# A change to a kernel

A Trainium2 kernel in Tile. Each change is traced through the code before it is run; then its result is given, and at the end why.

## The inputs

From the reference program:

~~~python
D_MODEL = 1024
BATCH = 1
SEQ = 512
DEPTH = 2
GRID_W = 64
CTX_LEN = 256
N_BRANCH = 4
BRANCH_W = 512
RW_HEADS = 8
RW_HEAD = 64
RW_C = RW_HEADS * RW_HEAD
RW_DECAY_LORA = 64
RW_ICLR_LORA = 64
RW_GN_EPS = 64e-5
RW_SHIFT_W = 3 * RW_C + RW_DECAY_LORA + RW_ICLR_LORA
CONV_CH = 512
CONV_K = 31
CONV_LN_EPS = 1e-5
WA_HEADS = 8
WA_KV_HEADS = 2
WA_HEAD = 64
WA_GROUP = WA_HEADS // WA_KV_HEADS
WINDOW = 128
BLOCK = 128
WA_SCALE = WA_HEAD ** -0.5
MLA_HEADS = 8
MLA_Q_RANK = 256
MLA_KV_RANK = 128
MLA_NOPE = 64
MLA_ROPE = 32
MLA_V = 64
MLA_SCALE = (MLA_NOPE + MLA_ROPE) ** -0.5
ROPE_BASE = 10000.0
NORM_EPS = 1e-6
IN_SPLITS = (
    ("rw", RW_SHIFT_W),
    ("cv_glu", 2 * CONV_CH),
    ("wa_q", WA_HEADS * WA_HEAD),
    ("wa_k", WA_KV_HEADS * WA_HEAD),
    ("wa_v", WA_KV_HEADS * WA_HEAD),
    ("mla_dq", MLA_Q_RANK),
    ("mla_dkv", MLA_KV_RANK),
    ("mla_kr", MLA_ROPE),
    ("z", N_BRANCH * BRANCH_W),
    ("gate", N_BRANCH * D_MODEL),
)
~~~

The reference program's inputs, by name, type and shape:

~~~text
x: float32 [1, 512, 1024]
c: float32 [1, 1024]
ctx: float32 [1, 256, 1024]
c_ctx: float32 [1024]
norm_w: float32 [2, 1024]
ada_w: float32 [2, 1024, 3072]
ada_b: float32 [2, 3072]
w_in: float32 [2, 1024, 10016]
rwkv_mu: float32 [2, 1664]
rwkv_w0: float32 [2, 2, 512]
rwkv_w_up: float32 [2, 2, 64, 512]
rwkv_a0: float32 [2, 2, 512]
rwkv_a_up: float32 [2, 2, 64, 512]
rwkv_k_k: float32 [2, 512]
rwkv_k_a: float32 [2, 512]
rwkv_r_k: float32 [2, 8, 64]
rwkv_gn_w: float32 [2, 512]
rwkv_gn_b: float32 [2, 512]
conv_w: float32 [2, 31, 512]
conv_b: float32 [2, 512]
conv_ln_w: float32 [2, 512]
conv_ln_b: float32 [2, 512]
attn_sink: float32 [2, 8]
mla_q_norm: float32 [2, 256]
mla_q_up: float32 [2, 256, 768]
mla_kv_norm: float32 [2, 128]
mla_kv_up: float32 [2, 128, 1024]
w_branch: float32 [2, 4, 512, 1024]
w_out: float32 [2, 1024, 1024]
final_norm_w: float32 [1024]
~~~

## The kernel

This version passes the check below. Parts that the changes do not touch are left out, as marked.

~~~python
import math
from contextlib import ExitStack
import numpy as np
import concourse.bass as bass
import concourse.tile as tile
from concourse import mybir
F32 = mybir.dt.float32
F32R = mybir.dt.float32r
BF16 = mybir.dt.bfloat16
AF = mybir.ActivationFunctionType
ALU = mybir.AluOpType
AX = mybir.AxisListType
PSUM = bass.MemoryType.PSUM
DRAM = bass.MemoryType.DRAM
D = 1024
KT = 8
TC, TX = 256, 512
TT_ = TC + TX
NL = 2
SEG_C, SEG_X = (0, TC), (TC, TT_)
C0 = math.exp(-0.5)
NCH = TT_ // 64
NCC = TC // 64
GT, GC, NG = 256, 4, 3
TILES = {}
def _tile_columns():
    cols = []
    def add(name, lst):
        TILES[name] = len(cols)
        cols.append(list(lst) + [-1] * (128 - len(lst)))
# ... lines 31 to 62 left out
def branch_rows(b, i):
    if b == 2:
        return list(range(64 * i, 64 * i + 64)) + list(range(64 * (4 + i), 64 * (4 + i) + 64))
    return list(range(128 * i, 128 * i + 128))
COLS = _tile_columns()
NT = len(COLS)
PAR = {}
def _par_layout():
    off = 0
    for name, n in (("nw", 8), ("adab", 24), ("mu", 13), ("w0", 8), ("a0", 8), ("kk", 4), ("ka", 4),
                    ("rk", 4), ("gnw", 4), ("gnb", 4), ("cb", 4), ("clw", 4), ("clb", 4), ("qn", 2),
                    ("kvn", 1), ("sink", 8), ("cw", 124), ("fnw", 8)):
        PAR[name] = (off, n)
        off += n
    return off
NPAR = _par_layout()
CST = {}
def _constants():
# ... lines 81 to 83 left out
    def add(name, a):
        nonlocal off
        CST[name] = (off, a.shape[1])
        parts.append(a.astype(f))
        off += a.shape[1]
# ... lines 89 to 92 left out
    add("mask", np.tile(np.concatenate([strict, incl], 1), (2, 1)))
    add("blk", np.kron(np.eye(2), np.ones((64, 64))))
    add("ones", np.ones((128, 128)))
    add("eye2", np.tile(np.eye(64), (2, 1)))
    add("scan", np.tile((np.arange(GT) % 64 != 0).astype(f)[None], (128, 1)))
    add("sel", (np.arange(128)[:, None] % 32 == np.arange(2)[None, :]).astype(f))
    return np.concatenate(parts, 1)
CONST = _constants()
NCONST = CONST.shape[1]
def _rope_tables():
# ... lines 103 to 105 left out
    def tab(q4):
        freqs = (np.float32(10000.0) ** (-np.arange(q4, dtype=f) / f(q4))).astype(f)
        cos, sin = np.zeros((4 * q4, TX), f), np.zeros((4 * q4, TX), f)
        for h in range(2):
            ang = pos[h][None, :] * freqs[:, None]
            for m in range(2):
                rows = slice(2 * q4 * h + q4 * m, 2 * q4 * h + q4 * (m + 1))
                cos[rows] = np.cos(ang)
                sin[rows] = np.sin(ang) * (-1 if m == 0 else 1)
        return cos, sin
# ... lines 116 to 125 left out
    return np.concatenate([np.tile(c, (2, 1)), np.tile(s, (2, 1)), m, rot, lo, hi], 1).astype(f)
ROPE = _rope_tables()
def pack(inp):
    f = np.float32
    A = {k: np.asarray(v) for k, v in inp.items()}
# ... lines 131 to 151 left out
    def put(name, a):
        o, n = PAR[name]
        par[:, :, o:o + n] = a.reshape(NL, n, 128).transpose(0, 2, 1)
# ... lines 155 to 169 left out
class Net:
    def __init__(self, es, tc, a, out, taps=None):
        self.es, self.tc, self.nc, self.a, self.out = es, tc, tc.nc, a, out
        self.taps = taps or {}
        self.uid = 0
        nc = self.nc
        self.cp = es.enter_context(tc.tile_pool(name="const", bufs=1))
        self.hp = es.enter_context(tc.tile_pool(name="hx", bufs=KT))
        self.wp = es.enter_context(tc.tile_pool(name="w", bufs=2))
        self.ps = es.enter_context(tc.tile_pool(name="ps", bufs=1, space=PSUM))
        self.dr = es.enter_context(tc.tile_pool(name="dr", bufs=1, space=DRAM))
        self.cst = self.cp.tile([128, NCONST], F32, name="cst")
        nc.sync.dma_start(self.cst, a["cst"])
    def n(self, s):
        self.uid += 1
        return f"{s}_{self.uid}"
    def c(self, name):
        o, n = CST[name]
        return self.cst[:, o:o + n]
    def pm(self, name, i=0, n=1):
        o, _ = PAR[name]
        return self.par[:, o + i:o + i + n]
    def pd(self, n=512):
        return self.ps.tile([128, n], F32, tag="d", name=self.n("d"), bufs=2)
    def psum(self, tag, shape, bufs):
        return self.pp.tile(shape, F32, tag=tag, name=self.n(tag), bufs=bufs)
    def pA(self, shape):
        return self.psum("A", shape, 3)
    def pB(self, shape):
        return self.psum("B", shape, 2)
    def pE(self, shape):
        return self.psum("E", shape, 1)
    def pS(self):
        return self.psum("S", [128, 1024], 2)
    def pT(self, shape):
        return self.psum("T", shape, 1)
    def tap(self, name, ap):
        if name in self.taps:
            self.nc.sync.dma_start(self.taps[name], ap)
    def split_w(self, src, n=1024):
        nc, tc = self.nc, self.tc
        out = []
        for o in range(0, n, 512):
            raw = self.wp.tile([128, 512], F32, tag="raw", name=self.n("raw"), bufs=3)
            hi = self.wp.tile([128, 512], F32R, tag="wh", name=self.n("wh"), bufs=3)
            lo = self.wp.tile([128, 512], F32R, tag="wl", name=self.n("wl"), bufs=3)
            with tc.high_priority(1000000):
                nc.sync.dma_start(raw, src[:, o:o + 512])
                nc.scalar.copy(hi, raw)
                nc.gpsimd.tensor_tensor(out=lo, in0=raw, in1=hi.bitcast(F32), op=ALU.subtract)
            out.append((hi, lo))
        return out
    def mm3(self, ps, wh, wl, xh, xl, first, last):
        mm = self.nc.tensor.matmul
        mm(ps, lhsT=wh, rhs=xh, start=first, stop=False)
        mm(ps, lhsT=wh, rhs=xl, start=False, stop=False)
        mm(ps, lhsT=wl, rhs=xh, start=False, stop=last)
    def dense(self, w, xs, segs):
        outs = []
        nk = len(xs)
        for s0, s1 in segs:
            ps = self.pd(s1 - s0)
            outs.append(ps)
            for h, (wh, wl) in enumerate(w):
                for i in range(4):
                    k, c = 4 * h + i, slice(128 * i, 128 * i + 128)
                    self.mm3(ps, wh[:, c], wl[:, c], xs[k][0][:, s0:s1], xs[k][1][:, s0:s1], k == 0, k == nk - 1)
        return outs
    def proj(self, l, name, segs):
        return self.dense(self.split_w(self.a["w_in"][l, TILES[name]]), self.hx, segs)
    def silu_c(self, xp):
        nc, cp = self.nc, self.cp
        cT = xp.tile([128, 16], F32, name="cT")
        nc.sync.dma_start(cT, self.a["cT"])
        th = xp.tile([128, 16], F32, name="cth")
        nc.scalar.activation(th, cT, AF.Tanh, scale=0.5)
        nc.vector.tensor_scalar(out=th, in0=th, scalar1=0.5, scalar2=0.5, op0=ALU.mult, op1=ALU.add)
        self.sc = cp.tile([128, KT, 32], F32, name="silc")
        nc.vector.memset(self.sc, 0.0)
        nc.vector.tensor_tensor(out=self.sc[:, :, 0:2], in0=cT.rearrange("p (k j) -> p k j", j=2),
                                in1=th.rearrange("p (k j) -> p k j", j=2), op=ALU.mult)
    def ada(self, pool, bufs, psum, l, fts, mod, par):
        nc = self.nc
        for ft in fts:
            bank = psum([128, 130])
            ps, pm = bank[:, :128], bank[:, 128:]
            for h in range(2):
                raw = pool.tile([128, 512], F32, tag="araw", name=self.n("ada"), bufs=bufs)
# ... lines 258 to 261 left out
            s = pool.tile([128, 128], F32, tag="adas", name=self.n("adas"), bufs=min(bufs, 2))
# ... lines 263 to 267 left out
    def ada_later(self, n=1):
        for _ in range(min(n, len(self.later))):
            self.ada(self.gp, 1, self.pT, *self.later.pop(0))
    def layer_params(self, l):
        nc, cp = self.nc, self.cp
        par = cp.tile([128, NPAR], F32, tag="par", name=f"par{l}", bufs=2)
        nc.sync.dma_start(par, self.a["par"][l])
        mod = cp.tile([128, 24, 2], F32, tag="mod", name=f"mod{l}", bufs=2)
        return par, mod
    def derived(self):
        nc = self.nc
        d = self.cp.tile([128, 64], F32, tag="dpar", name=self.n("dpar"), bufs=1)
        self.dp = {}
        off = 0
        for name, src, m, b in (("mu1", "mu", -1.0, 1.0), ("muh", "mu", 0.5, 0.0), ("w0h", "w0", 0.5, 0.0),
                                ("a0h", "a0", 0.5, 0.0), ("ka1", "ka", -0.5, 1.0), ("kah", "ka", 0.5, 0.0)):
            n = PAR[src][1]
            nc.vector.tensor_scalar(out=d[:, off:off + n], in0=self.pm(src, 0, n), scalar1=m, scalar2=b,
                                    op0=ALU.mult, op1=ALU.add)
            self.dp[name] = d[:, off:off + n]
            off += n
    def rstd(self, pool, sqs, scale, eps, segs, nm):
        nc = self.nc
        out = pool.tile([128, TT_], F32, tag="rstd", name=self.n(nm), bufs=1)
        for s0, s1 in segs:
            ps = self.pB([128, s1 - s0])
            for i, sq in enumerate(sqs):
                nc.tensor.matmul(ps, lhsT=self.c("ones"), rhs=sq[:, s0:s1], start=i == 0, stop=i == len(sqs) - 1)
            nc.vector.tensor_scalar(out=out[:, s0:s1], in0=ps, scalar1=scale, scalar2=eps, op0=ALU.mult, op1=ALU.add)
            nc.scalar.activation(out[:, s0:s1], out[:, s0:s1], AF.Sqrt)
            nc.vector.reciprocal(out[:, s0:s1], out[:, s0:s1])
        return out
    def norm_mod(self, l, xt):
        nc, tc = self.nc, self.tc
        with tc.tile_pool(name=f"nm{l}", bufs=2, reuse_waits="tile") as pool:
            A = self.cp.tile([128, KT, 2], F32, tag="modA", name=self.n("modA"), bufs=1)
            sqs = []
            for k in range(KT):
                sq = pool.tile([128, TT_], F32, tag="sq", name=self.n("sq"), bufs=2)
# ... lines 307 to 310 left out
            for k in range(KT):
                nc.vector.scalar_tensor_tensor(out=A[:, k], in0=self.mod[:, 8 + k, :], scalar=1.0,
                                               in1=self.pm("nw", k, 1).to_broadcast([128, 2]), op0=ALU.add, op1=ALU.mult)
                hi = self.hp.tile([128, TT_], F32R, tag="hxh", name=self.n("hxh"))
                lo = self.hp.tile([128, TT_], F32R, tag="hxl", name=self.n("hxl"))
                t = pool.tile([128, TT_], F32, tag="hxt", name=self.n("hxt"), bufs=3)
# ... lines 317 to 324 left out
    def shift_mix(self, rp, pss, segs, m, o):
        nc = self.nc
        for ps, (s0, s1) in zip(pss, segs):
            n = s1 - s0
            f = rp.tile([128, TX + 2], F32, tag="f", name=self.n("f"), bufs=1)
            nc.gpsimd.memset(f[:, 0:n + 2:n + 1], 0.0)
            nc.scalar.copy(f[:, 1:1 + n], ps)
            nc.gpsimd.tensor_tensor(out=o[:, s0:s1], in0=f[:, 0:n], in1=f[:, 2:2 + n], op=ALU.add)
            nc.scalar.activation(f[:, 1:1 + n], f[:, 1:1 + n], AF.Identity, scale=self.dp["mu1"][:, m:m + 1])
            nc.vector.scalar_tensor_tensor(out=o[:, s0:s1], in0=o[:, s0:s1], scalar=self.dp["muh"][:, m:m + 1],
                                           in1=f[:, 1:1 + n], op0=ALU.mult, op1=ALU.add)
    def rwkv(self, l, rp):
# ... lines 337 to 339 left out
        wa = rp.tile([128, TT_], F32, tag="wa", name=self.n("wa"), bufs=1)
# ... lines 341 to 344 left out
        def fill(n):
            for _ in range(min(n, len(units))):
                units.pop(0)()
        self.rwkv_proj(l, rp, 0)
        st = self.rwkv_state(l, rp, 0)
# ... lines 350 to 376 left out
    def rwkv_proj(self, l, rp, p):
        nc = self.nc
        both = (SEG_C, SEG_X)
        for i, nm in ((1, "k"), (2, "v"), (0, "r")):
            segs = (SEG_X,) if self.last and nm == "r" else both
            t = rp.tile([128, TT_], F32, tag="stg", name=self.n("stg"), bufs=1)
            self.shift_mix(rp, self.proj(l, f"{nm}{p}", segs), segs, 4 * i + p, t)
            d = self.dr.tile([128, TT_], F32, tag=f"{nm}mix", name=self.n(f"{nm}mix"), bufs=4)
            self.rkv[nm, p] = d
            nc.sync.dma_start(d[:, segs[0][0]:TT_], t[:, segs[0][0]:TT_])
    def rwkv_state(self, l, rp, p):
        nc = self.nc
        st = {"p": p, "KB": {}, "KR": {}, "v2": {}, "M": None, "o": {}, "c": None}
        st["wup"] = rp.tile([128, 2, 128], F32, tag="wup", name=self.n("wup"), bufs=1)
        nc.sync.dma_start(st["wup"], self.a["w_up"][l].rearrange("p (d c) -> p d c", d=2)[:, :, 128 * p:128 * p + 128])
        st["Dl"] = rp.tile([128, 2, NCH], F32, tag="Dl", name=self.n("Dl"), bufs=2)
        st["bon"] = self.dr.tile([128, TT_], F32, tag="bon", name=self.n("bon"), bufs=2)
        return st
    def rwkv_prep(self, rp, g, wa, st):
        nc = self.nc
        p = st["p"]
        s0, s1 = GT * g, GT * g + GT
        n = GT
        readout = not (self.last and g == 0)
        for x in ((0,) if g == 0 else (1, 2) if g == 1 else ()):
            st["KB"][x] = rp.tile([128, 2, GC, 2, 64], F32, tag="KB", name=self.n("KB"), bufs=4)
            st["KR"][x] = rp.tile([128, GC, 2, 2, 64], F32, tag="KR", name=self.n("KR"), bufs=4)
            st["v2"][x] = rp.tile([128, GC, 2, 64], F32, tag="v2", name=self.n("v2"), bufs=4)
        dest = (g, (0, 2, 1)[g])
        ch = lambda ap: ap.rearrange("p (c t) -> p c t", t=64)
        T = lambda nm, tag="tmp", bufs=4: rp.tile([128, GT], F32, tag=tag, name=self.n(nm), bufs=bufs)
        V, S, P = nc.vector, nc.scalar, nc.gpsimd
        col = lambda nm, i: self.pm(nm, i)
        dcol = lambda nm, i: self.dp[nm][:, i:i + 1]
        Dl = st["Dl"]
# ... lines 412 to 416 left out
        P.tensor_copy(st["v2"][dest[0]][:, :, 1, :], ch(v))
        S.copy(st["v2"][dest[1]][:, :, 0, :], ch(v)[:, ::-1, ::-1])
        sq = T("sq")
        S.activation(sq, k, AF.Square, scale=col("kk", p))
        ps = self.pE([128, n])
        nc.tensor.matmul(ps, lhsT=self.c("blk"), rhs=sq, start=True, stop=True)
        inv = T("inv")
        V.tensor_scalar(out=inv, in0=ps, scalar1=1e-24, scalar2=None, op0=ALU.max)
# ... lines 425 to 427 left out
        V.scalar_tensor_tensor(out=kk, in0=k, scalar=col("kk", p), in1=inv, op0=ALU.mult, op1=ALU.mult)
        kx, ky = T("kx"), T("ky")
        V.tensor_scalar(out=kx, in0=k, scalar1=dcol("kah", p), scalar2=None, op0=ALU.mult)
        V.tensor_scalar(out=ky, in0=k, scalar1=dcol("ka1", p), scalar2=None, op0=ALU.mult)
        kds = []
        for d in range(2):
# ... lines 434 to 452 left out
            L = T("L")
            V.tensor_tensor_scan(out=L, data0=self.c("scan"), data1=lw, initial=0.0, op0=ALU.mult, op1=ALU.add)
            E = rp.tile([128, GC, 65], F32, tag="E", name=self.n("E"), bufs=1)
# ... lines 456 to 475 left out
    def rwkv_gram(self, rp, st):
# ... lines 477 to 479 left out
        for c in range(0, NCH, 2):
            x, cl = c // GC, c % GC
            KB, KR = st["KB"][x], st["KR"][x]
            w = 64 if (self.last and x == 0) else 128
            G = rp.tile([128, 2, 2, 2, 128], F32, tag="G", name=self.n("G"), bufs=NCH // 2 + 1)
# ... lines 485 to 498 left out
    def rwkv_inverse(self, rp, st):
        nc = self.nc
        V, S, P = nc.vector, nc.scalar, nc.gpsimd
        Gs = st["G"]
        nb = 2 * NCH
        T = lambda nm, tag: rp.tile([128, 32, 32], F32, tag=tag, name=self.n(nm), bufs=1)
        AT, B, X = T("AT", "AT"), T("B", "B"), T("X", "X")
        P.memset(AT[:, :, nb:32], 0.0)
        for x, G in enumerate(Gs):
# ... lines 508 to 513 left out
        V.transpose(out=flat(B), in_=flat(AT))
        P.memset(X, 0.0)
        P.memset(flat(X)[:, ::33], 1.0)
        tmp = rp.tile([128, 256], F32, tag="Xt", name=self.n("Xt"), bufs=1)
# ... lines 518 to 523 left out
        U, TA = T("U", "AT"), T("TA", "B")
        V.transpose(out=TA.rearrange("p q s -> p s q"), in_=X)
        V.transpose(out=U.rearrange("p q t -> p t q"), in_=X.rearrange("p s t -> p t s"))
        Y = T("Y", "X")
        TM = rp.tile([128, nb, 64], F32, tag="TM", name=self.n("TM"), bufs=1)
# ... lines 529 to 535 left out
        for q0, q1 in ((0, 16), (16, 24)):
            ps = self.pA([128, q1 - q0, 32])
            for q in range(q0, q1):
                for d in range(2):
                    a, b = slice(64 * d, 64 * d + 32), slice(64 * d + 32, 64 * d + 64)
                    nc.tensor.matmul(ps[b, q - q0, :], lhsT=Gq[q // 4][a, q % 4, d, 32:64], rhs=TA[a, q, :],
                                     start=True, stop=True)
            for d in range(2):
                b = slice(64 * d + 32, 64 * d + 64)
                S.copy(Y[b, q0:q1, :], ps[b])
            ps = self.pA([128, q1 - q0, 32])
            for q in range(q0, q1):
                for d in range(2):
                    a, b = slice(64 * d, 64 * d + 32), slice(64 * d + 32, 64 * d + 64)
                    nc.tensor.matmul(ps[a, q - q0, :], lhsT=Y[b, q, :], rhs=TM[b, q, 32:64], start=True, stop=True)
            for d in range(2):
                a = slice(64 * d, 64 * d + 32)
                S.mul(TM[a, q0:q1, 32:64], ps[a], -1.0)
    def rwkv_chunk(self, rp, st, c):
        cur = st["c"] or self.chunk_front(rp, st, c)
        st["c"] = self.chunk_front(rp, st, c + 2) if c + 2 < NCH else None
        self.chunk_back(rp, st, c, *cur)
    def chunk_front(self, rp, st, c):
        nc = self.nc
        V, S, mm = nc.vector, nc.scalar, nc.tensor.matmul
        half = (slice(0, 64), slice(64, 128))
        ident = self.c("ident")
        g, cl = c // GC, c % GC
        KB, KR, v2, G, TM = st["KB"][g], st["KR"][g], st["v2"][g], st["G"][c // 2], st["TM"]
        T = lambda nm, shape, bufs=2: rp.tile(shape, F32, tag=nm, name=self.n(nm), bufs=bufs)
        psa = self.pA([128, 2, 2, 128])
        psb = self.pA([128, 2, 2, 128])
        for i in range(2):
            for d in range(2):
                nc.tensor.transpose(psa[:, i, d], KB[:, d, cl + i].rearrange("p a b -> p (a b)"), ident)
        for i in range(2):
            nc.tensor.transpose(psb[:, 0, i], KR[:, cl + i, 0].rearrange("p a b -> p (a b)"), ident)
            nc.tensor.transpose(psb[:, 1, i], v2[:, cl + i].rearrange("p a b -> p (a b)"), ident)
        KBt = T("KBt", [128, 2, 2, 2, 64])
        X = T("Xc", [128, 2, 2, 128], 1)
        VU = T("VU", [128, 2, 2, 2, 64])
        S.copy(KBt.rearrange("p i d j n -> p (i d j n)"), psa.rearrange("p i d n -> p (i d n)"))
        S.copy(X[:, :, :, 0:64], psb[:, 0].rearrange("p i (j n) -> p i j n", j=2))
        for d in range(2):
            h = half[1 - d]
            V.tensor_copy(VU[h, d], psb[h, 1].rearrange("p i (j v) -> p i j v", j=2))
        ps = self.pA([128, 2, 2, 64])
        for i in range(2):
            for j in range(2):
                for d in range(2):
                    h = half[1 - d]
                    mm(ps[half[d], i, j], lhsT=G[h, j, i, d, 0:64], rhs=VU[h, d, i, j], start=True, stop=True)
        S.mul(X[:, :, :, 64:128], ps, -1.0)
        ps = self.pA([128, 2, 2, 128])
        for i in range(2):
            for j in range(2):
                for d in range(2):
                    h = half[d]
                    mm(ps[h, i, j], lhsT=TM[h, 2 * c + 2 * j + i, :], rhs=X[h, i, j, :], start=True, stop=True)
        W = T("W", [128, 2, 2, 64], 1)
        V.tensor_copy(W, ps[:, :, :, 0:64])
        for d in range(2):
            h = half[d]
            S.copy(VU[h, d], ps[h, :, :, 64:128])
        return KBt, VU, W
    def chunk_back(self, rp, st, c, KBt, VU, W):
        nc, tc = self.nc, self.tc
        V, S, mm = nc.vector, nc.scalar, nc.tensor.matmul
        half = (slice(0, 64), slice(64, 128))
        g, cl = c // GC, c % GC
        KR, G, Dl = st["KR"][g], st["G"][c // 2], st["Dl"]
        T = lambda nm, shape, bufs=2: rp.tile(shape, F32, tag=nm, name=self.n(nm), bufs=bufs)
        read = not (self.last and g == 0)
        PT = T("PT", [128, 2, 2, 64])
        RT = T("RT", [128, 2, 2, 64])
        pps = [self.pB([128, 2, 2, 64]) for d in range(2)]
        for x in range(2 if read else 1):
            for i in range(2):
                for j in range(2):
                    for d in range(2):
                        h = half[d]
                        mm(pps[d][half[j], x, i], lhsT=W[h, i, j],
                           rhs=G[h, j, i, d, 64:128] if x else KBt[h, i, d, j], start=True, stop=True)
        for d, pp in enumerate(pps):
            V.tensor_tensor(out=PT[:, d], in0=self.c("eye2").unsqueeze(1).to_broadcast([128, 2, 64]), in1=pp[:, 0],
                            op=ALU.subtract)
            if read:
                V.tensor_tensor(out=RT[:, d], in0=KR[:, cl:cl + 2, 1, d, :], in1=pp[:, 1], op=ALU.subtract)
        ps = self.pB([128, 2, 2, 64])
        for i in range(2):
            for d in range(2):
                for j in range(2):
                    mm(ps[half[j], d, i], lhsT=KBt[:, i, d, j], rhs=VU[:, d, i, j], start=True, stop=True)
        Q = T("Q", [128, 2, 2, 64])
        V.tensor_tensor(out=Q, in0=ps, in1=Dl[:, :, c:c + 2].unsqueeze(3).to_broadcast([128, 2, 2, 64]), op=ALU.mult)
        Ms = []
        for i in range(2):
            M = st["M"]
            Ms.append(M)
            if c + i == NCH - 1:
                break
            if M is None:
                st["M"] = Q[:, :, 0]
                continue
            pm = self.pB([128, 2, 64])
            for d in range(2):
                for j in range(2):
                    mm(pm[half[j], d], lhsT=PT[half[j], d, i], rhs=M[half[j], d], start=True, stop=True)
            M2 = T("M", [128, 2, 64], 2)
            for d in range(2):
                V.scalar_tensor_tensor(out=M2[:, d], in0=pm[:, d], scalar=Dl[:, d, c + i:c + i + 1], in1=Q[:, d, i],
                                       op0=ALU.mult, op1=ALU.add)
            st["M"] = M2
        if not read:
            return
        po = self.pB([128, 2, 2, 64])
        with tc.manual_schedule(engines={mybir.EngineType.PE}):
            for i in range(2):
                m0 = Ms[i]
                for d in range(2):
                    for j in range(2):
                        mm(po[half[j], d, i], lhsT=VU[:, d, i, j], rhs=G[:, j, i, d, 64:128],
                           start=True, stop=m0 is None)
                    if m0 is not None:
                        for j in range(2):
                            mm(po[half[j], d, i], lhsT=m0[half[j], d], rhs=RT[half[j], d, i], start=False, stop=True)
        sg, e0, e1 = (0, 0, NCC) if g == 0 else (1, NCC, NCH)
        if c == e0:
            st["o"][sg] = rp.tile([128, 64 * (e1 - e0)], F32, tag=f"o{sg}", name=self.n("o"), bufs=1)
        o = st["o"][sg]
        for d in range(2):
# ... lines 667 to 669 left out
            if c < (e0 + e1) // 2:
                S.copy(dst, po[:, d])
            else:
                V.tensor_tensor(out=dst, in0=dst, in1=po[:, d], op=ALU.add)
    def rwkv_post(self, rp, p, st):
        nc = self.nc
        V, S = nc.vector, nc.scalar
        for g in range(1 if self.last else 0, NG):
# ... lines 678 to 681 left out
            ps = self.pB([128, n])
            nc.tensor.matmul(ps, lhsT=self.c("blk"), rhs=x, start=True, stop=True)
            V.scalar_tensor_tensor(out=x, in0=ps, scalar=-1.0 / 64, in1=x, op0=ALU.mult, op1=ALU.add)
            sq = rp.tile([128, n], F32, tag="gsq", name=self.n("gsq"), bufs=1)
            S.activation(sq, x, AF.Square)
            ps = self.pB([128, n])
            nc.tensor.matmul(ps, lhsT=self.c("blk"), rhs=sq, start=True, stop=True)
            V.tensor_scalar(out=sq, in0=ps, scalar1=1.0 / 64, scalar2=64e-5, op0=ALU.mult, op1=ALU.add)
            S.activation(sq, sq, AF.Sqrt)
            V.reciprocal(sq, sq)
            V.tensor_tensor(out=x, in0=x, in1=sq, op=ALU.mult)
            S.activation(x, x, AF.Identity, bias=self.pm("gnb", p), scale=self.pm("gnw", p))
            bv = rp.tile([128, n], F32, tag="gsq", name=self.n("bl"), bufs=1)
            nc.sync.dma_start(bv, st["bon"][:, s0:s1])
            V.tensor_tensor(out=x, in0=x, in1=bv, op=ALU.add)
            nc.sync.dma_start(self.y[0][:, p, s0:s1], x)
    def side_units(self, l, rp):
        nc = self.nc
        V, S = nc.vector, nc.scalar
# ... lines 701 to 703 left out
        def store(name, t, segs):
            self.sp[name] = self.dr.tile([128, TT_], F32, tag="sp" + name, name=self.n("sp" + name), bufs=1)
            s0, s1 = segs[0][0], segs[-1][1]
            nc.sync.dma_start(self.sp[name][:, s0:s1], t[:, s0:s1])
        def plain(name, segs):
            t = rp.tile([128, TT_], F32, tag="stg", name=self.n("stg"), bufs=1)
            for ps, (s0, s1) in zip(self.proj(l, name, segs), segs):
                S.copy(t[:, s0:s1], ps)
            store(name, t, segs)
        def glu(i):
            t = rp.tile([128, TT_], F32, tag="stg", name=self.n("stg"), bufs=1)
            for ps, (s0, s1) in zip(self.proj(l, f"gb{i}", full), full):
                S.activation(t[:, s0:s1], ps, AF.Tanh, scale=0.5)
            for ps, (s0, s1) in zip(self.proj(l, f"ga{i}", full), full):
                V.scalar_tensor_tensor(out=t[:, s0:s1], in0=t[:, s0:s1], scalar=1.0, in1=ps,
                                       op0=ALU.add, op1=ALU.mult)
            store(f"u{i}", t, full)
            self.conv_taps(l, rp, i)
        def gate(b, i):
            t = rp.tile([128, TT_], F32, tag="stg", name=self.n("stg"), bufs=1)
            for ps, (s0, s1) in zip(self.proj(l, f"z{b}{i}", full), full):
                S.activation(t[:, s0:s1], ps, AF.Tanh, scale=0.5)
                V.scalar_tensor_tensor(out=t[:, s0:s1], in0=t[:, s0:s1], scalar=1.0, in1=ps,
                                       op0=ALU.add, op1=ALU.mult)
            store(f"z{b}{i}", t, full)
# ... lines 729 to 733 left out
    def conv_taps(self, l, rp, i):
        nc, tc = self.nc, self.tc
        V, S = nc.vector, nc.scalar
        with tc.high_priority(-1000000):
            self.cv[i] = self.dr.tile([128, TT_], F32, tag=f"cv{i}", name=self.n("cv"), bufs=1)
            for s0, s1 in (SEG_C, SEG_X) if l < NL - 1 else (SEG_X,):
                n = s1 - s0
                u = rp.tile([128, TX + 30], F32, tag="cu", name=self.n("cu"), bufs=1)
# ... lines 742 to 744 left out
                acc = rp.tile([128, TX], F32, tag="cacc", name=self.n("cacc"), bufs=1)[:, :n]
# ... lines 746 to 752 left out
    def conv_norm(self, l, cp):
        nc = self.nc
        V, S = nc.vector, nc.scalar
        segs = (SEG_X, SEG_C) if l < NL - 1 else (SEG_X,)
        ln = self.cp.tile([128, 8], F32, tag="lnh", name=self.n("lnh"), bufs=1)
        o = PAR["clw"][0]
        V.tensor_scalar(out=ln, in0=self.par[:, o:o + 8], scalar1=0.5, scalar2=None, op0=ALU.mult)
        y = self.y[1]
        for s0, s1 in segs:
            n = s1 - s0
            xs = []
            for i in range(4):
                x = cp.tile([128, TX], F32, tag="cx", name=self.n("cx"), bufs=4)[:, :n]
# ... lines 766 to 772 left out
            for i in range(4):
                V.scalar_tensor_tensor(out=xs[i], in0=ps, scalar=-1.0 / 512, in1=xs[i], op0=ALU.mult, op1=ALU.add)
                sq = cp.tile([128, TX], F32, tag="ctmp", name=self.n("csq"), bufs=1)[:, :n]
                S.activation(sq, xs[i], AF.Square)
                nc.tensor.matmul(pv, lhsT=self.c("ones"), rhs=sq, start=i == 0, stop=i == 3)
            r = cp.tile([128, TX], F32, tag="crs", name=self.n("crs"), bufs=1)[:, :n]
# ... lines 779 to 781 left out
            for i in range(4):
# ... lines 783 to 785 left out
                th = cp.tile([128, TX], F32, tag="ctmp", name=self.n("cth"), bufs=1)[:, :n]
# ... lines 787 to 789 left out
    def softmax(self, ap, rows, scale, sink=None):
        nc = self.nc
        V, S = nc.vector, nc.scalar
        n = len(rows)
        st = ap.tile([128, 6, 4], F32, tag="st", name=self.n("st"), bufs=3)
        m, nm, tot, e = st[:, 0], st[:, 1], st[:, 2], st[:, 3]
        for i, (scores, P) in enumerate(rows):
# ... lines 797 to 809 left out
        for i, (_, P) in enumerate(rows):
            V.tensor_scalar(out=P, in0=P, scalar1=st[:, 4, i:i + 1], scalar2=None, op0=ALU.mult)
    def pt_copy(self, out, in_):
        self.alt = getattr(self, "alt", 0) + 1
        if self.alt % 2:
            self.nc.scalar.copy(out, in_)
        else:
            self.nc.vector.tensor_copy(out, in_)
    def window(self, l, ap):
        nc = self.nc
        V, S, P_ = nc.vector, nc.scalar, nc.gpsimd
        both = (SEG_C, SEG_X)
        full = both if l < NL - 1 else (SEG_X,)
        ident = self.c("ident")
        rt = ap.tile([128, 2 * TX + 384], F32, tag="rope", name=self.n("rope"), bufs=1)
# ... lines 825 to 827 left out
        mk = ap.tile([128, 3, 128], BF16, tag="wmask", name=self.n("wmask"), bufs=1)
        V.tensor_copy(mk[:, 0:2], rt[:, 2 * TX + 128:].rearrange("p (a b) -> p a b", a=2))
        V.tensor_copy(mk[:, 2], ident)
        sk8 = self.cp.tile([128, 8], F32, tag="sk8", name=self.n("sk8"), bufs=1)
        V.tensor_scalar(out=sk8, in0=self.pm("sink", 0, 8), scalar1=8.0, scalar2=None, op0=ALU.mult)
        def rope(x):
            ps = self.pS()[:, :TX]
            nc.tensor.matmul(ps, lhsT=rot, rhs=x, start=True, stop=True)
            t = ap.tile([128, TX], F32, tag="rtmp", name=self.n("rtmp"), bufs=1)
            V.tensor_tensor(out=t, in0=ps, in1=sin, op=ALU.mult)
            V.tensor_tensor(out=x, in0=x, in1=cos, op=ALU.mult)
            P_.tensor_tensor(out=x, in0=x, in1=t, op=ALU.add)
        k = ap.tile([128, TT_], F32, tag="ak", name=self.n("ak"), bufs=1)
        nc.sync.dma_start(k, self.sp["ak"])
        rope(k[:, TC:])
        v = ap.tile([128, TT_], F32, tag="av", name=self.n("av"), bufs=1)
        nc.sync.dma_start(v, self.sp["av"])
        vt = ap.tile([128, 6, 128], F32, tag="avt", name=self.n("avt"), bufs=1)
# ... lines 846 to 866 left out
        def readout(Ps, kblocks, kv, acc, dst):
            rows = slice(64 * kv, 64 * kv + 64)
            for x, kb in enumerate(kblocks):
# ... lines 870 to 872 left out
                PT = ap.tile([128, 512], F32, tag="aPT", name=self.n("aPT"), bufs=2)
# ... lines 874 to 876 left out
            if kv:
                st = ap.tile([128, 4, 128], F32, tag="aO", name=self.n("aO"), bufs=1)
                S.copy(st, acc)
                nc.sync.dma_start(dst, st)
        for seg in full[::-1]:
# ... lines 882 to 884 left out
            for i in range(4):
                q = ap.tile([128, TX], F32, tag="aq", name=self.n("aq"), bufs=4)[:, :s1 - s0]
# ... lines 887 to 891 left out
            for b in range(nb):
# ... lines 893 to 895 left out
                for kv in range(2):
                    rows = slice(64 * kv, 64 * kv + 64)
                    Ps = [ap.tile([128, 640], F32, tag="aP", name=self.n("aP"), bufs=8)[:, :128 * len(kblocks)]
# ... lines 899 to 908 left out
    def hilo(self, pool, src, tag, rows=128, bufs=1):
        n = src.shape[-1]
        hi = pool.tile([128, n], F32R, tag=tag + "h", name=self.n(tag + "h"), bufs=bufs)
        lo = pool.tile([128, n], F32R, tag=tag + "l", name=self.n(tag + "l"), bufs=bufs)
        self.nc.scalar.copy(hi[:rows], src)
        self.nc.vector.tensor_tensor(out=lo[:rows], in0=src, in1=hi[:rows].bitcast(F32), op=ALU.subtract)
        return hi, lo
    def mla(self, l, ap):
        nc = self.nc
        V, S, P_ = nc.vector, nc.scalar, nc.gpsimd
        both = (SEG_C, SEG_X)
        full = both if l < NL - 1 else (SEG_X,)
        ident = self.c("ident")
        rp = ap.tile([128, TX], F32, tag="rope", name=self.n("ropem"), bufs=1)
        nc.sync.dma_start(rp, self.a["rope"][:, 2 * TX:3 * TX])
        def load(name, s0, s1, tag):
            t = ap.tile([128, s1 - s0], F32, tag=tag, name=self.n(name), bufs=1)
            nc.sync.dma_start(t, self.sp[name][:, s0:s1])
            return t
        def weights(src, tag):
            w = ap.tile([128, src.shape[-1]], F32, tag="mPT", name=self.n("mw"), bufs=2)
            nc.sync.dma_start(w, src)
            return self.hilo(ap, w, tag)
        def normed(names, s0, s1, par):
            xs = [load(nm, s0, s1, tag) for nm, tag in zip(names, ("mqh", "mql"))]
            n = s1 - s0
            r = ap.tile([128, n], F32, tag="mO", name=self.n("mrs"), bufs=1)
            ps = self.pS()[:, :n]
            for i, x in enumerate(xs):
                sq = ap.tile([128, n], F32, tag="mtmp", name=self.n("msq"), bufs=1)
# ... lines 939 to 946 left out
        ckh = ap.tile([128, TT_], F32R, tag="ckh", name=self.n("ckh"), bufs=1)
        ckl = ap.tile([128, TT_], F32R, tag="ckl", name=self.n("ckl"), bufs=1)
        for s0, s1 in both:
# ... lines 950 to 952 left out
        vt = ap.tile([128, 6, 512], F32, tag="mvt", name=self.n("mvt"), bufs=1)
        wh, wl = weights(self.a["kv_up"][l][:, 512:1024], "mw")
# ... lines 955 to 959 left out
        Kh = ap.tile([128, TT_], F32R, tag="mKh", name=self.n("mKh"), bufs=1)
        Kl = ap.tile([128, TT_], F32R, tag="mKl", name=self.n("mKl"), bufs=1)
        rr = slice(64, 96)
        kr = load("kr", TC, TT_, "mqh")
        t = ap.tile([128, TX], F32, tag="mtmp", name=self.n("mt"), bufs=1)
        V.tensor_tensor(out=t[rr], in0=kr[96:128], in1=rp[96:128], op=ALU.mult)
        V.tensor_tensor(out=kr[rr], in0=kr[rr], in1=rp[rr], op=ALU.mult)
        V.tensor_tensor(out=kr[rr], in0=kr[rr], in1=t[rr], op=ALU.add)
        S.copy(Kh[rr, TC:], kr[rr])
        V.tensor_tensor(out=Kl[rr, TC:], in0=kr[rr], in1=Kh[rr, TC:].bitcast(F32), op=ALU.subtract)
        kc = load("kr", 0, TC, "mqh")
        S.copy(Kh[rr, :TC], kc[rr])
        V.tensor_tensor(out=Kl[rr, :TC], in0=kc[rr], in1=Kh[rr, :TC].bitcast(F32), op=ALU.subtract)
        pending = []
        def readout(Ps, h, nb, nk, s0, s1):
# ... lines 975 to 977 left out
            for kb in range(nk):
# ... lines 979 to 981 left out
                PT = ap.tile([128, n], F32, tag="mPT", name=self.n("mPT"), bufs=2)
# ... lines 983 to 985 left out
            st = ap.tile([128, n], F32, tag="mO", name=self.n("mO"), bufs=1)
            S.copy(st[rows], acc[rows])
            nc.sync.dma_start(self.y[3][rows, h // 2, s0:s1], st[rows])
        for s0, s1 in full[::-1]:
# ... lines 990 to 995 left out
            for hp in range(4):
                qw = weights(self.a["q_up"][l][:, 512 * hp:512 * hp + 512], "mw")
                kuh, kul = weights(self.a["kv_up"][l][:, 128 * hp:128 * hp + 128], "mku")
                for hh in range(2):
# ... lines 1000 to 1012 left out
                    qf = ap.tile([128, n], F32, tag="mtmp", name=self.n("mqf"), bufs=1)
# ... lines 1014 to 1021 left out
                    def scores(b):
                        bs = slice(128 * b, 128 * b + 128)
                        ps = self.pS()
                        for k0 in range(0, t1, 512):
                            k1 = min(k0 + 512, t1)
                            self.mm3(ps[:, k0:k1], qh[0:96, bs], ql[0:96, bs], Kh[0:96, k0:k1], Kl[0:96, k0:k1], True, True)
                        return ps[:, :t1]
                    Ps = []
                    for b in range(nb):
                        P = ap.tile([128, TT_], F32, tag="mP", name=self.n("mP"), bufs=7)[:, :t1]
# ... lines 1032 to 1038 left out
    def merge(self, l, mp, gp, order):
        nc = self.nc
        V, S, P_ = nc.vector, nc.scalar, nc.gpsimd
# ... lines 1042 to 1044 left out
        for b in order:
            us = []
            for i in range(4):
                y = gp.tile([128, TT_], F32, tag="yl", name=self.n("yl"), bufs=1)
                nc.sync.dma_start(y[:, t0:t1], self.y[b][:, i, t0:t1])
                zt = gp.tile([128, TT_], F32, tag="zt", name=self.n("zt"), bufs=1)
                nc.sync.dma_start(zt[:, t0:t1], self.sp[f"z{b}{i}"][:, t0:t1])
                V.tensor_tensor(out=zt[:, t0:t1], in0=zt[:, t0:t1], in1=y[:, t0:t1], op=ALU.mult)
                uh = gp.tile([128, TT_], F32R, tag="uh", name=self.n("uh"), bufs=4)
                ul = gp.tile([128, TT_], F32R, tag="ul", name=self.n("ul"), bufs=4)
# ... lines 1055 to 1057 left out
            for f in range(8):
                th = gp.tile([128, TT_], F32, tag="gt", name=self.n("gt"), bufs=2)
# ... lines 1060 to 1063 left out
                if first:
                    m[f] = mp.tile([128, TT_], F32, tag="m", name=self.n("m"), bufs=8)
# ... lines 1066 to 1072 left out
        for f in range(8):
            hi = self.hp.tile([128, TT_], F32R, tag="hxh", name=self.n("mh"))
            lo = self.hp.tile([128, TT_], F32R, tag="hxl", name=self.n("ml"))
# ... lines 1076 to 1078 left out
        g = self.cp.tile([128, 8, 2], F32, tag="g4", name=self.n("g4"), bufs=1)
        V.tensor_scalar(out=g, in0=self.mod[:, 16:24, :], scalar1=0.25, scalar2=None, op0=ALU.mult)
        xn = []
        for f in range(8):
            x = gp.tile([128, TT_], F32, tag="yl", name=self.n("xr"), bufs=1)
            nc.sync.dma_start(x[:, t0:t1], self.x_res[f][:, t0:t1])
            o = mp.tile([128, TT_], F32, tag="m", name=self.n("xn"), bufs=8)
# ... lines 1086 to 1091 left out
    def run(self):
        nc, tc, a = self.nc, self.tc, self.a
        self.y = [self.dr.tile([128, 4, TT_], F32, name=f"y{b}") for b in range(4)]
        xt, held = [], ExitStack()
        xp = held.enter_context(tc.tile_pool(name="x0", bufs=1))
        self.silu_c(xp)
        for k in range(KT):
            t = xp.tile([128, TT_], F32, name=f"x{k}")
# ... lines 1100 to 1103 left out
        for l in range(NL):
            self.par, self.mod = nxt
            self.derived()
            with tc.tile_pool(name=f"ps0{l}", bufs=1, space=PSUM, reuse_waits="tile") as self.pp:
# ... lines 1108 to 1111 left out
            with tc.tile_pool(name=f"p1{l}", bufs=4, reuse_waits="tile") as rp, \
                    tc.tile_pool(name=f"ps1{l}", bufs=1, space=PSUM, reuse_waits="tile") as self.pp:
# ... lines 1114 to 1120 left out
            mp = held.enter_context(tc.tile_pool(name=f"m{l}", bufs=1, reuse_waits="tile"))
            with tc.tile_pool(name=f"g{l}", bufs=1, reuse_waits="tile") as gp:
                self.gp = gp
                with tc.tile_pool(name=f"ps2{l}", bufs=1, space=PSUM, reuse_waits="tile") as self.pp:
                    with tc.tile_pool(name=f"w{l}", bufs=1, reuse_waits="tile") as ap:
                        self.conv_norm(l, ap)
                        self.window(l, ap)
                    with tc.tile_pool(name=f"l{l}", bufs=1, reuse_waits="tile") as ap:
# ... lines 1129 to 1133 left out
            if l < NL - 1:
                x1 = self.dr.tile([KT, 128, TT_], F32, name="x1")
# ... lines 1136 to 1138 left out
        with tc.tile_pool(name="fin", bufs=1, reuse_waits="tile") as fp, \
                tc.tile_pool(name="psf", bufs=1, space=PSUM, reuse_waits="tile") as self.pp:
            sqs = []
            for k in range(KT):
                sq = fp.tile([128, TT_], F32, tag="sq", name=self.n("fsq"), bufs=2)
# ... lines 1144 to 1146 left out
            for k in range(KT):
                t = fp.tile([128, TX], F32, tag="fo", name=self.n("fo"), bufs=2)
# ... lines 1149 to 1152 left out
FILL = (4, 5, 5, 8, 8)
WA_SCALE = 64 ** -0.5
MLA_SCALE = 96 ** -0.5
def kernel(**inputs):
# ... lines 1157 to 1160 left out
    aps = {k: nc.dram_tensor(f"in_{k}", v.shape, mybir.dt.from_np(v.dtype), kind="ExternalInput").ap()
           for k, v in arrays.items()}
    out = nc.dram_tensor("out_y", (KT, 128, TX), F32, kind="ExternalOutput").ap()
# ... lines 1164 to 1169 left out
~~~

## The check

Each version is built for the chip and then run in the instruction-level simulator with its race detector on. The run must end, and the outputs must be finite and agree with the reference within bounds. A version can fail by a data race, a semaphore race, a deadlock, NaN or inf, wrong values, a read of memory that it has not written, or a refusal by the build. The simulator fills memory that was never written with NaN and refuses most reads of bytes that still belong to an earlier tile. Tile gives a tile its slot at its first write; tiles of one tag take their slots in the order in which the code first writes them, while other ready work may be reordered; a deadlock over slots is found when the kernel is built. The race detector takes semaphore waits and drains, with what follows from them, as order. Queue order serves between TensorE's matmuls and transposes, except in the row-tile case below; on another engine it does not order a compute instruction's write after an earlier compute instruction's read, whatever the distance. It also counts as data races, when nothing orders them, two engines on one PSUM bank and 32-partition quadrant, reads included; two matmuls from different row tiles of one tiling mode into one bank and quadrant; and two Pool instructions in which different Q7 cores both read or both write the same 16 partitions, the cores being counted from each operand's start partition. A wait on an engine's compute instruction covers its earlier compute instructions. Most reads of SBUF or PSUM bytes last written under another tensor's name are refused, padding included.

## Change 1, to the kernel above

~~~diff
--- before.py
+++ after.py
@@ -196,9 +196,11 @@
     def pA(self, shape):
         return self.psum("A", shape, 3)
     def pB(self, shape):
-        return self.psum("B", shape, 2)
+        return self.psum("B", shape, 1)
     def pE(self, shape):
         return self.psum("E", shape, 1)
+    def pO(self, shape):
+        return self.psum("O", shape, 1)
     def pS(self):
         return self.psum("S", [128, 1024], 2)
     def pT(self, shape):
@@ -557,98 +559,73 @@
         self.chunk_back(rp, st, c, *cur)
     def chunk_front(self, rp, st, c):
         nc = self.nc
-        V, S, mm = nc.vector, nc.scalar, nc.tensor.matmul
         half = (slice(0, 64), slice(64, 128))
         ident = self.c("ident")
         g, cl = c // GC, c % GC
-        KB, KR, v2, G, TM = st["KB"][g], st["KR"][g], st["v2"][g], st["G"][c // 2], st["TM"]
+        KB, v2 = st["KB"][g], st["v2"][g]
         T = lambda nm, shape, bufs=2: rp.tile(shape, F32, tag=nm, name=self.n(nm), bufs=bufs)
         psa = self.pA([128, 2, 2, 128])
-        psb = self.pA([128, 2, 2, 128])
+        psb = self.pA([128, 2, 128])
         for i in range(2):
             for d in range(2):
                 nc.tensor.transpose(psa[:, i, d], KB[:, d, cl + i].rearrange("p a b -> p (a b)"), ident)
         for i in range(2):
-            nc.tensor.transpose(psb[:, 0, i], KR[:, cl + i, 0].rearrange("p a b -> p (a b)"), ident)
-            nc.tensor.transpose(psb[:, 1, i], v2[:, cl + i].rearrange("p a b -> p (a b)"), ident)
+            nc.tensor.transpose(psb[:, i], v2[:, cl + i].rearrange("p a b -> p (a b)"), ident)
         KBt = T("KBt", [128, 2, 2, 2, 64])
-        X = T("Xc", [128, 2, 2, 128], 1)
         VU = T("VU", [128, 2, 2, 2, 64])
-        S.copy(KBt.rearrange("p i d j n -> p (i d j n)"), psa.rearrange("p i d n -> p (i d n)"))
-        S.copy(X[:, :, :, 0:64], psb[:, 0].rearrange("p i (j n) -> p i j n", j=2))
+        nc.scalar.copy(KBt.rearrange("p i d j n -> p (i d j n)"), psa.rearrange("p i d n -> p (i d n)"))
         for d in range(2):
             h = half[1 - d]
-            V.tensor_copy(VU[h, d], psb[h, 1].rearrange("p i (j v) -> p i j v", j=2))
-        ps = self.pA([128, 2, 2, 64])
-        for i in range(2):
-            for j in range(2):
-                for d in range(2):
-                    h = half[1 - d]
-                    mm(ps[half[d], i, j], lhsT=G[h, j, i, d, 0:64], rhs=VU[h, d, i, j], start=True, stop=True)
-        S.mul(X[:, :, :, 64:128], ps, -1.0)
-        ps = self.pA([128, 2, 2, 128])
-        for i in range(2):
-            for j in range(2):
-                for d in range(2):
-                    h = half[d]
-                    mm(ps[h, i, j], lhsT=TM[h, 2 * c + 2 * j + i, :], rhs=X[h, i, j, :], start=True, stop=True)
-        W = T("W", [128, 2, 2, 64], 1)
-        V.tensor_copy(W, ps[:, :, :, 0:64])
-        for d in range(2):
-            h = half[d]
-            S.copy(VU[h, d], ps[h, :, :, 64:128])
-        return KBt, VU, W
-    def chunk_back(self, rp, st, c, KBt, VU, W):
+            nc.vector.tensor_copy(VU[h, d], psb[h].rearrange("p i (j v) -> p i j v", j=2))
+        return KBt, VU
+    def chunk_back(self, rp, st, c, KBt, VU):
         nc, tc = self.nc, self.tc
-        V, S, mm = nc.vector, nc.scalar, nc.tensor.matmul
+        V, S, P, mm = nc.vector, nc.scalar, nc.gpsimd, nc.tensor.matmul
         half = (slice(0, 64), slice(64, 128))
         g, cl = c // GC, c % GC
-        KR, G, Dl = st["KR"][g], st["G"][c // 2], st["Dl"]
+        KR, G, TM, Dl = st["KR"][g], st["G"][c // 2], st["TM"], st["Dl"]
         T = lambda nm, shape, bufs=2: rp.tile(shape, F32, tag=nm, name=self.n(nm), bufs=bufs)
         read = not (self.last and g == 0)
-        PT = T("PT", [128, 2, 2, 64])
-        RT = T("RT", [128, 2, 2, 64])
-        pps = [self.pB([128, 2, 2, 64]) for d in range(2)]
-        for x in range(2 if read else 1):
-            for i in range(2):
-                for j in range(2):
-                    for d in range(2):
-                        h = half[d]
-                        mm(pps[d][half[j], x, i], lhsT=W[h, i, j],
-                           rhs=G[h, j, i, d, 64:128] if x else KBt[h, i, d, j], start=True, stop=True)
-        for d, pp in enumerate(pps):
-            V.tensor_tensor(out=PT[:, d], in0=self.c("eye2").unsqueeze(1).to_broadcast([128, 2, 64]), in1=pp[:, 0],
-                            op=ALU.subtract)
-            if read:
-                V.tensor_tensor(out=RT[:, d], in0=KR[:, cl:cl + 2, 1, d, :], in1=pp[:, 1], op=ALU.subtract)
-        ps = self.pB([128, 2, 2, 64])
-        for i in range(2):
-            for d in range(2):
-                for j in range(2):
-                    mm(ps[half[j], d, i], lhsT=KBt[:, i, d, j], rhs=VU[:, d, i, j], start=True, stop=True)
-        Q = T("Q", [128, 2, 2, 64])
-        V.tensor_tensor(out=Q, in0=ps, in1=Dl[:, :, c:c + 2].unsqueeze(3).to_broadcast([128, 2, 2, 64]), op=ALU.mult)
         Ms = []
         for i in range(2):
             M = st["M"]
             Ms.append(M)
+            D = Dl[:, :, c + i:c + i + 1]
+            z, u, q = self.pB([128, 2, 64]), self.pB([128, 2, 64]), self.pB([128, 2, 64])
+            with tc.manual_schedule(engines={mybir.EngineType.PE}):
+                for j in range(2):
+                    for d in range(2):
+                        h = half[1 - d]
+                        mm(z[half[d], j], lhsT=G[h, j, i, d, 0:64], rhs=VU[h, d, i, j], start=True, stop=M is None)
+                    if M is not None:
+                        for d in range(2):
+                            mm(z[half[d], j], lhsT=KR[half[j], cl + i, 0, d, :], rhs=M[half[j], d],
+                               start=False, stop=True)
+            X = T("Xc", [128, 2, 64])
+            S.mul(X, z, -1.0)
+            for j in range(2):
+                for d in range(2):
+                    h = half[d]
+                    mm(u[h, j], lhsT=TM[h, 2 * c + 2 * j + i, :], rhs=X[h, j], start=True, stop=True)
+            S.copy(VU[half[0], 0, i], u[half[0]])
+            V.tensor_copy(VU[half[1], 1, i], u[half[1]])
             if c + i == NCH - 1:
                 break
-            if M is None:
-                st["M"] = Q[:, :, 0]
-                continue
-            pm = self.pB([128, 2, 64])
             for d in range(2):
                 for j in range(2):
-                    mm(pm[half[j], d], lhsT=PT[half[j], d, i], rhs=M[half[j], d], start=True, stop=True)
-            M2 = T("M", [128, 2, 64], 2)
+                    mm(q[half[j], d], lhsT=KBt[:, i, d, j], rhs=VU[:, d, i, j], start=True, stop=True)
+            st["M"] = M2 = T("M", [128, 2, 64], 3)
+            if M is None:
+                V.tensor_tensor(out=M2, in0=q, in1=D.to_broadcast([128, 2, 64]), op=ALU.mult)
+                continue
+            MD = T("MD", [128, 2, 64])
+            P.tensor_tensor(out=MD, in0=M, in1=D.to_broadcast([128, 2, 64]), op=ALU.mult)
             for d in range(2):
-                V.scalar_tensor_tensor(out=M2[:, d], in0=pm[:, d], scalar=Dl[:, d, c + i:c + i + 1], in1=Q[:, d, i],
+                V.scalar_tensor_tensor(out=M2[:, d], in0=q[:, d], scalar=D[:, d], in1=MD[:, d],
                                        op0=ALU.mult, op1=ALU.add)
-            st["M"] = M2
         if not read:
             return
-        po = self.pB([128, 2, 2, 64])
+        po = self.pO([128, 2, 2, 64])
         with tc.manual_schedule(engines={mybir.EngineType.PE}):
             for i in range(2):
                 m0 = Ms[i]
@@ -658,7 +635,8 @@
                            start=True, stop=m0 is None)
                     if m0 is not None:
                         for j in range(2):
-                            mm(po[half[j], d, i], lhsT=m0[half[j], d], rhs=RT[half[j], d, i], start=False, stop=True)
+                            mm(po[half[j], d, i], lhsT=m0[half[j], d], rhs=KR[half[j], cl + i, 1, d, :],
+                               start=False, stop=True)
         sg, e0, e1 = (0, 0, NCC) if g == 0 else (1, NCC, NCH)
         if c == e0:
             st["o"][sg] = rp.tile([128, 64 * (e1 - e0)], F32, tag=f"o{sg}", name=self.n("o"), bufs=1)
@@ -679,12 +657,12 @@
             s0, s1 = GT * g, GT * g + GT
             b = 0 if g == 0 else s0 - TC
             x = st["o"][min(g, 1)][:, b:b + n]
-            ps = self.pB([128, n])
+            ps = self.pO([128, n])
             nc.tensor.matmul(ps, lhsT=self.c("blk"), rhs=x, start=True, stop=True)
             V.scalar_tensor_tensor(out=x, in0=ps, scalar=-1.0 / 64, in1=x, op0=ALU.mult, op1=ALU.add)
             sq = rp.tile([128, n], F32, tag="gsq", name=self.n("gsq"), bufs=1)
             S.activation(sq, x, AF.Square)
-            ps = self.pB([128, n])
+            ps = self.pO([128, n])
             nc.tensor.matmul(ps, lhsT=self.c("blk"), rhs=sq, start=True, stop=True)
             V.tensor_scalar(out=sq, in0=ps, scalar1=1.0 / 64, scalar2=64e-5, op0=ALU.mult, op1=ALU.add)
             S.activation(sq, sq, AF.Sqrt)
~~~

### Trace

1. Inventory, in diff order.
 - `pB` goes from 2 slots to 1, and a new `pO` has tag "O" with 1 slot.
 - `chunk_front` loses the KR transposes, the `G`·`VU` product, the `TM` product, `X` and `W`. `psb` becomes [128, 2, 128].
 - `chunk_back` loses `PT`, `RT`, `pps`, `ps`, `Q` and `pm`. For each `i` it gains PSUM tiles `z`, `u`, `q` on tag "B", SBUF `X` (tag "Xc", 2 slots), `M` (3 slots) and `MD` (2 slots, written by Pool).
 - `z` is built by two kinds of matmul inside a `manual_schedule` on PE.
 - The readout accumulates with `KR[half[j], cl + i, 1, d, :]` in place of `RT`.
 - `rwkv_post` takes `pO` for both of its sums.

2. PSUM space. Before: d 2 + A 3 + B 2 + E 1 = 8 banks. After: d 2 + A 3 + B 1 + E 1 + O 1 = 8. `z`, `u` and `q` are 2·64·4 = 512 bytes each, and `po` is 1024. Everything fits a bank.

3. Can the single B slot deadlock? First writes run `z`, `u`, `q`, then the next `z`. `u` needs `X`, which needs `S.mul(X, z, -1.0)`, the only reader of `z`; after that `z` can go. `q` needs both copies of `u` into `VU`. The next `z` needs the `q` slot, freed by the `M2` writes. At c + i = 11 the loop breaks before `q` is written, and a tile takes its slot only at first write. No cycle appears. `po` has its own tag, freed by the copies or adds into `o`.

4. `chunk_front`. `psa` is 2·2·128·4 = 2048 bytes, one bank; `psb` is 1024. `psb[h].rearrange("p i (j v) -> p i j v", j=2)` gives [64, 2, 2, 64], as does `VU[h, d]`. The v halves land on `half[1 - d]` and the u halves on `half[d]`, so all of `VU[:, d, i]` is written before `q` reads it. The u half comes from `S.copy(VU[half[0], 0, i], u[half[0]])` and the Vector copy of the other half.

5. Those two copies read one bank from two engines. Their partitions are 0-63 and 64-127, which share no quadrant. The Trainium skill's PSUM page reports clean runs for different quadrants of one bank, so this pair closes.

6. New operands. `MD` on Pool reads `M` and `Dl`, both SBUF. `D.to_broadcast([128, 2, 64])` starts from [128, 2, 1]. `scalar=D[:, d]` is [128, 1]. Locally `D` hides the module constant 1024, which this function does not otherwise use. Legal.

7. Lifetime of `M`. At c = 2, `Ms` holds the state from c = 1 and one more, while `st["M"]` makes a third: three slots. The following write takes the slot whose readers come earlier in the code. No order cycle is seen.

8. Now `z`. Question: which rows of the array feed each output quadrant? First trip, c = 0, i = 0: `M is None`, so only `lhsT=G[h, j, i, d, 0:64], rhs=VU[h, d, i, j]` with `h = half[1 - d]` runs. Output partitions 0-63 (d = 0) are fed from rows 64-127, and 64-127 from rows 0-63. One row tile per output half; nothing conflicts.

9. Trip c = 0, i = 1: `M` exists. In order for d = 0, output `z[0:64, j]`:
 - j = 0: G, rows 64-127, start=True;
 - j = 0: `KR[half[j], ...]` with `half[0]`, rows 0-63, start=False;
 - j = 1: G, rows 64-127, start=True;
 - j = 1: KR, rows 64-127, start=False.
 For d = 1, output `z[64:128, j]`: G rows 0-63; KR j = 0 rows 0-63; G rows 0-63; KR j = 1 rows 64-127.
 So the j = 0, d = 0 pair and the j = 1, d = 1 pair come from different row tiles into one bank and the same quadrants, and even the same addresses. Both sides are 64 rows by 64 columns, hence one tiling mode.

10. Does anything order the two? `manual_schedule` fixes the issue order on PE. The skill's PSUM page says different row tiles may not access one bank at the same time, and leaves the synchronisation to software; such pairs raised a collision or gave wrong sums. Tile itself supplies only queue order between two TensorE instructions. The KR matmul also waits for `M`, but `M` came from the previous `q`, not from this G matmul, so that wait does not cover G. No reader on another engine sits between them: `S.mul(X, z, -1.0)` follows all eight matmuls. The pair is unordered.

11. Could the accumulation flags be a further fault? Each j finishes before the next start=True clears its quadrant bits, so in issue order the sums are right. The removed code kept row tiles apart: `pps[d]` used one tile per d because its rows were `half[d]`, and `pm[half[j], d]` used rows `half[j]`. The new `z` mixes the two layouts.

12. Other PSUM targets. `u[h, j]` takes rows `h` to output `h`: one row tile each. `q` has all 128 rows. `po[half[j], d, i]` gets 128-row `VU` matmuls and then rows `half[j]`, so the only 64-row tile in each quadrant is its own. `rwkv_post` uses full 128-row `blk`. These close.

13. Middle and last trips. At c = 4, both i repeat step 9. At c = 10, i = 1, `z` still has the conflict before the break. The unprinted lines of `rwkv` and `rwkv_gram` do not bear on it.

14. Forecast: the build should go through on space and slots, and the arithmetic agrees in issue order. From c = 0, i = 1 the detector should meet G and KR matmuls of different row tiles in one bank and quadrant of `z`, with no wait between them. That is certain in the code on every schedule and ranks ahead of any value question: a data race.

Verdict before the run: it fails with a data race (chance of passing: 5 in 100).

### Result

The version deadlocked.

~~~text
DeadlockException: Deadlock detected!
Tile sq_69_395 (needed by I-396, InstActivation from kernel.py::309) is waiting for a slot of tag 'sq' of pool 'nm0' (bufs=2); all of that tag's slots are held by sq_67_391, sq_68_393.
Tile B_77_420 (needed by I-421, InstMatmult from kernel.py::297) is waiting for a slot of tag 'B' of pool 'ps00' (bufs=1); all of that tag's slots are held by B_76_408.
Tile raw_138_752 (needed by I-755, InstDMACopy from kernel.py::219) is waiting for a slot of tag 'raw' of pool 'w' (bufs=3); all of that tag's slots are held by raw_117_604, raw_126_675, raw_129_681.
Tile wh_118_605 (needed by I-608, InstTensorCopy from kernel.py::220) is waiting for a slot of tag 'wh' of pool 'w' (bufs=3); all of that tag's slots are held by wh_104_523, wh_107_529, wh_115_599.
Tile dpar_3015_16154 (needed by I-16155, InstTensorScalarPtr from kernel.py::287) is waiting for a slot of tag 'dpar' of pool 'const' (bufs=1); all of that tag's slots are held by dpar_1_105.
Tile lnh_4397_23166 (needed by I-23167, InstTensorScalarPtr from kernel.py::737) is waiting for a slot of tag 'lnh' of pool 'const' (bufs=1); all of that tag's slots are held by lnh_1529_8728.
Tile sk8_4414_23235 (needed by I-23236, InstTensorScalarPtr from kernel.py::810) is waiting for a slot of tag 'sk8' of pool 'const' (bufs=1); all of that tag's slots are held by sk8_1560_8858.
If the tiles on a line above must be live at the same time, raise bufs= for their tag or give some of them another tag.
  line 1142, in kernel: with tile.TileContext(nc) as tc, ExitStack() as es:
~~~

## Trying a fix

Pool `ps00` has one B slot, held by `B_76`; `B_77` waits for it at the `rstd` matmul, while `sq_69` waits for `sq_67` or `sq_68`. `rstd` reads every `sq` once per segment. `B_76` needs all eight squares, but the two `sq` slots free only after the second segment's matmuls, which write `B_77`. The change's `pB` line, 2 to 1, closed that circle. The other lines are probably queued behind it. A repair must supply two B slots. Putting `pO` on the same tag keeps the chunk pool at 2 + 3 + 2 + 1 = 8 banks and restores the first pool's count. Steps 9 and 10 of the trace also hold for `z`: here its KR products with j equal to d are given another bank, so they go to `y` and Vector subtracts them from `X`.

~~~diff
--- before.py
+++ after.py
@@ -197,9 +197,9 @@
         return self.psum("A", shape, 3)
     def pB(self, shape):
-        return self.psum("B", shape, 1)
+        return self.psum("B", shape, 2)
     def pE(self, shape):
         return self.psum("E", shape, 1)
     def pO(self, shape):
-        return self.psum("O", shape, 1)
+        return self.psum("B", shape, 2)
     def pS(self):
         return self.psum("S", [128, 1024], 2)
@@ -592,16 +592,25 @@
             Ms.append(M)
             D = Dl[:, :, c + i:c + i + 1]
-            z, u, q = self.pB([128, 2, 64]), self.pB([128, 2, 64]), self.pB([128, 2, 64])
+            z = self.pB([128, 2, 64])
             with tc.manual_schedule(engines={mybir.EngineType.PE}):
                 for j in range(2):
                     for d in range(2):
                         h = half[1 - d]
-                        mm(z[half[d], j], lhsT=G[h, j, i, d, 0:64], rhs=VU[h, d, i, j], start=True, stop=M is None)
+                        mm(z[half[d], j], lhsT=G[h, j, i, d, 0:64], rhs=VU[h, d, i, j],
+                           start=True, stop=M is None or j == d)
                     if M is not None:
-                        for d in range(2):
-                            mm(z[half[d], j], lhsT=KR[half[j], cl + i, 0, d, :], rhs=M[half[j], d],
-                               start=False, stop=True)
+                        mm(z[half[1 - j], j], lhsT=KR[half[j], cl + i, 0, 1 - j, :], rhs=M[half[j], 1 - j],
+                           start=False, stop=True)
             X = T("Xc", [128, 2, 64])
             S.mul(X, z, -1.0)
+            if M is not None:
+                y = self.pB([128, 64])
+                for d in range(2):
+                    h = half[d]
+                    mm(y[h], lhsT=KR[h, cl + i, 0, d, :], rhs=M[h, d], start=True, stop=True)
+                for d in range(2):
+                    h = half[d]
+                    V.tensor_tensor(out=X[h, d], in0=X[h, d], in1=y[h], op=ALU.subtract)
+            u = self.pB([128, 2, 64])
             for j in range(2):
                 for d in range(2):
@@ -612,4 +621,5 @@
             if c + i == NCH - 1:
                 break
+            q = self.pB([128, 2, 64])
             for d in range(2):
                 for j in range(2):
~~~

Both segment sums of `rstd` can be open again, so the squares drain. In `z` each output half now comes only from the opposite rows, and in `y` only from its own. Tag B is first written as `z`, `y`, `u`, `q`, with at most two needed together, and space stays at 8 banks. The remaining risk is the manual block waiting for `M` while an earlier product still needs TensorE, or a fault that the deadlock hid. Chance of passing: 77 in 100.

The patched version passed the check.

The run confirms that the whole patch builds and passes; it was not run on a chip. It cures the deadlock. Of the products with j equal to d, only the KR ones move to `y`; the G ones stay in `z`. That hunk was not tested alone. Given up are the single B slot and the readout's separate bank; added are the tile `y` and one Vector subtraction per half once `M` exists. The try says that a repair must supply two B slots, which is too strict: two slots for `rstd` under its own tag, or enough `sq` slots to hold all eight squares, would also break that circle.

## Why change 1 failed

The deciding rule, that a tile waits until a slot of its tag is free, is in the message. With two B slots both segments could accumulate as each square appeared, and that protected the original kernel. Each square is read once per segment, so its slot is free only after the last segment has read it. The call that passes the squares to `rstd` is in left-out lines; the message shows both waits, at the write of a square and at the matmul of `rstd`.

On a chip. The build stops while the instructions are being ordered, so no program exists and nothing reaches a chip.

The trace in hindsight. Step 3 asked whether the single B slot could deadlock, but followed only `z`, `u`, `q`. It assumed that `pB` served only the chunk code. `ps = self.pB([128, s1 - s0])` in `rstd` is printed, as are `tag="sq"` with `bufs=2` and `for k in range(KT):`. Step 2 counted banks, not tiles live together. Step 14's claim that the build goes through on slots was false, and the verdict named a data race where the build ended in a deadlock.

The race of steps 9 and 10 was not run, since the build stopped first. Its rule, on different row tiles in one bank, stands in the skill's PSUM page and the check. The patched version does not have this fault: each half of `z` takes only the opposite rows, and each half of `y` only its own.

To carry over. When a change lowers the slot count in a shared PSUM helper, check every caller of it, including those outside the edited function. Where a caller re-reads more source tiles than their tag has slots, once per accumulator, all its accumulators must be able to be open together.
